# A change to a kernel

A Trainium2 kernel in Tile for eight cores. Each change is traced through the code before it is run; then its result is given, and at the end why.

## The inputs

From the reference program:

~~~python
D_MODEL = 1024
BATCH = 1
SEQ = 512
DEPTH = 1
CHUNK = 64
D_MIX = D_MODEL
HG_HEADS = 4
HG_DK = 128
HG_DV = 128
HG_WIDTH = HG_HEADS * HG_DV
AT_HEADS = 8
AT_DH = 64
AT_WIDTH = AT_HEADS * AT_DH
Q_RANK = 256
KV_RANK = 128
IDX_HEADS = 4
IDX_DH = 64
TOPK_MAX = 256
IN_SIZES = (
    HG_HEADS * HG_DK,
    HG_HEADS * HG_DK,
    HG_HEADS * HG_DV,
    HG_HEADS * HG_DV,
    Q_RANK,
    KV_RANK,
    IDX_DH,
    IDX_HEADS,
)
D_IN = sum(IN_SIZES)
IN_SPLITS = tuple(int(v) for v in np.cumsum(IN_SIZES)[:-1])
N_EXPERTS = 64
TOP_K = 8
N_GROUPS = 8
TOPK_GROUPS = 4
D_EXPERT = 256
D_SHARED = 256
ROUTED_SCALE = 2.5
ALPHA = (2.0 * DEPTH) ** 0.25
BETA = (8.0 * DEPTH) ** -0.25
LN_EPS = 1e-5
RMS_EPS = 1e-6
kernel_name = "hybrid_hgrn2_dsa_moe_deepnorm"
_drawn_inputs = setup_float32
def setup_float32(seed: int = 0) -> dict:
    key = jax.random.key(0)
    ks = jax.random.split(key, 32)
    f32 = jnp.float32
    L = DEPTH
    def nrm(k, shape, s):
        return jax.random.normal(k, shape, f32) * s
    return {
        "x": jax.random.normal(ks[0], (BATCH, SEQ, D_MODEL), f32),
        "w_in": nrm(ks[1], (L, D_MODEL, D_IN), D_MODEL ** -0.5),
        "hg_lb_logits": nrm(ks[2], (DEPTH + 1, HG_HEADS * HG_DK), 0.1),
        "hg_norm_g": 1.0 + nrm(ks[3], (L, HG_DV), 0.02),
        "q_norm_g": 1.0 + nrm(ks[4], (L, Q_RANK), 0.02),
        "w_q_up": nrm(ks[5], (L, Q_RANK, AT_WIDTH), Q_RANK ** -0.5),
        "w_qidx_up": nrm(ks[6], (L, Q_RANK, IDX_HEADS * IDX_DH), Q_RANK ** -0.5),
        "kv_norm_g": 1.0 + nrm(ks[7], (L, KV_RANK), 0.02),
        "w_kv_up": nrm(ks[8], (L, KV_RANK, 2 * AT_WIDTH), KV_RANK ** -0.5),
        "idx_ln_g": 1.0 + nrm(ks[9], (L, IDX_DH), 0.02),
        "idx_ln_b": nrm(ks[10], (L, IDX_DH), 0.02),
        "w_out": nrm(ks[11], (L, D_MIX, D_MODEL), BETA * D_MIX ** -0.5),
        "ln1_g": 1.0 + nrm(ks[12], (L, D_MODEL), 0.02),
        "ln1_b": nrm(ks[13], (L, D_MODEL), 0.02),
        "w_router": nrm(ks[14], (L, D_MODEL, N_EXPERTS), D_MODEL ** -0.5),
        "router_bias": nrm(ks[15], (L, N_EXPERTS), 0.01),
        "w_e_gate": nrm(ks[16], (L, N_EXPERTS, D_MODEL, D_EXPERT), D_MODEL ** -0.5),
        "w_e_up": nrm(ks[17], (L, N_EXPERTS, D_MODEL, D_EXPERT), D_MODEL ** -0.5),
        "w_e_down": nrm(ks[18], (L, N_EXPERTS, D_EXPERT, D_MODEL), BETA * D_EXPERT ** -0.5),
        "w_s_gate": nrm(ks[19], (L, D_MODEL, D_SHARED), D_MODEL ** -0.5),
        "w_s_up": nrm(ks[20], (L, D_MODEL, D_SHARED), D_MODEL ** -0.5),
        "w_s_down": nrm(ks[21], (L, D_SHARED, D_MODEL), BETA * D_SHARED ** -0.5),
        "ln2_g": 1.0 + nrm(ks[22], (L, D_MODEL), 0.02),
        "ln2_b": nrm(ks[23], (L, D_MODEL), 0.02),
    }
def setup_float32(seed=0):
    import zlib
    import numpy as np
    out = dict(_drawn_inputs(seed))
    spreads = {}
    factors = {'hg_lb_logits': 6.32,
     'hg_norm_g': 3.286,
     'kv_norm_g': 3.865,
     'ln2_g': 2.827,
     'ln2_b': 2.91}
    for name, (base, spread) in spreads.items():
        noise = np.random.default_rng([zlib.crc32(name.encode()), seed]).standard_normal(out[name].shape)
        drawn = base * np.exp(spread * noise) if base else spread * noise
        out[name] = __import__('jax').numpy.asarray(drawn.astype(out[name].dtype))
    for name, factor in factors.items():
        out[name] = (out[name] * factor).astype(out[name].dtype)
    return out
def setup_inputs():
    return {k: jnp.asarray(v).astype(jnp.bfloat16) for k, v in setup_float32(0).items()}
~~~

## The kernel

This version passes the check below. Parts that the changes do not touch are left out, as marked.

~~~python
import numpy as np
from concourse import mybir, bass
from concourse.kernels.custom_comms import mesh
dt = mybir.dt
A = mybir.AluOpType
AF = mybir.ActivationFunctionType
AX = mybir.AxisListType
ET = mybir.EngineType
F32, BF, F16, U32, I32, U8 = dt.float32, dt.bfloat16, dt.float16, dt.uint32, dt.int32, dt.uint8
GROUPS = [list(range(8))]
ALPHA = 2.0 ** 0.25
LN_EPS = 1e-5
RMS_EPS = 1e-6
NEG = -1e30
C = 104
NROW = 512 + 128
NEXTRA = (512 + C - 1) // C - 1
def input_shard_spec():
    e = ("core_a", "core_b", "hbm")
    return {
        "w_e_gate": (None, e, None, None),
        "w_e_up": (None, e, None, None),
        "w_e_down": (None, e, None, None),
    }
def kernel(tc, ins, outs):
    nc = tc.nc
    V, S, G, T, SP = nc.vector, nc.scalar, nc.gpsimd, nc.tensor, nc.sync
    out = outs[0]
    x = ins["x"]
    w_in = ins["w_in"]
    pid = nc.partition_id()
    head = nc.snap(pid // 2)
    hhalf = nc.snap(pid % 2)
    from contextlib import ExitStack
    ctx = ExitStack()
    with ctx:
        ctx.enter_context(nc.allow_non_contiguous_dma(reason="small parameter loads"))
        ctx.enter_context(nc.allow_low_precision("fp16 activations"))
        pool = ctx.enter_context(tc.sbuf_pool(name="sb", bufs=1))
        ring = ctx.enter_context(tc.sbuf_pool(name="ring", bufs=2))
        psp = ctx.enter_context(tc.psum_pool(name="ps", bufs=8))
        dram = ctx.enter_context(tc.tile_pool(name="dr", bufs=1, space=bass.MemoryType.DRAM))
        def ps(shape, dtype=F32, name="pt", tag="b"):
            return psp.tile(shape, dtype, tag=tag, name=name, bufs=6 if tag == "b" else 1)
        ALIAS = {}
        for tg, names in {
            "A0": "xT we6a", "A1": "w_dsa we6b", "A2": "kva we7a", "A3": "w_out pf",
            "B0": "rl lnp", "B1": "kkT w_r", "B2": "st oT",
            "C0": "xc oar xg4", "C1": "ef base", "C2": "l1 xg5", "C3": "l2 lnna xg6", "C4": "eq rr xg7",
            "C5": "bcs rr2", "C6": "zt lnnb", "C7": "w_q orow",
            "D0": "w_qup xg0", "D1": "w_kv xg1", "D2": "wqid gcp ye0", "D3": "wkv16 ye1", "D4": "w_f xgT0", "D5": "smask xgT1",
            "D6": "gg xg3", "D7": "kf xg2", "D8": "salibi oneh0", "D9": "xoT oneh1",
            "F0": "kn pb0 h16", "F1": "cn pb1 hT", "F8": "kinv pbT0", "F9": "qdec pbT1", "G1": "ktb kit scr1", "F3": "cm oa", "F5": "ckT on", "F6": "wk sg0", "F7": "scr sg1",
            "E0": "w_v ha0", "E1": "w_qidx ha1",
        }.items():
            for n in names.split():
                ALIAS[n] = tg
        def sb(shape, dtype, name):
            return pool.tile(shape, dtype, name=name, tag=ALIAS.get(name, name))
        def hold(dst, src):
            G.tensor_copy(dst, src)
        S.preload_act_table_set("natural_log_exp_and_others")
        xT = sb([128, 8, 512], BF, "xT")
        w_dsa = sb([128, 8, 452], BF, "w_dsa")
        S.dma_start(out=w_dsa[:], in_=w_in[0, :, 2048:2500].rearrange("(k p) c -> p k c", p=128))
        for j in range(4):
            SP.dma_start_transpose(out=xT[:, :, j * 128:(j + 1) * 128], in_=x[0, j * 128:(j + 1) * 128, :])
        w_q = sb([128, 8, 128], BF, "w_q")
        w_f = sb([128, 8, 128], BF, "w_f")
        w_v = sb([128, 8, 64], BF, "w_v")
        def colslice(c0, n):
            return w_in[0][:, bass.ds(c0, n)].rearrange("(k p) c -> p k c", p=128)
        qng = sb([128, 2], BF, "qng")
        S.dma_start(out=qng[:], in_=ins["q_norm_g"][0].rearrange("(k p) -> p k", p=128))
        ilng = sb([128, 2, 64], BF, "ilng")
        S.dma_start(out=ilng[:, 0, :], in_=ins["idx_ln_g"][0].partition_broadcast(128))
        S.dma_start(out=ilng[:, 1, :], in_=ins["idx_ln_b"][0].partition_broadcast(128))
        w_qidx = sb([128, 2, 256], BF, "w_qidx")
        SP.dma_start(out=w_qidx[:], in_=ins["w_qidx_up"][0].rearrange("(k p) c -> p k c", p=128))
        SP.dma_start(out=w_f[:], in_=colslice(512 + head * 128, 128))
        kvng = sb([128, 1], BF, "kvng")
        SP.dma_start(out=kvng[:], in_=ins["kv_norm_g"][0].rearrange("(p o) -> p o", o=1))
        lbl = sb([128, 2], BF, "lbl")
        SP.dma_start(out=lbl[:], in_=ins["hg_lb_logits"][:, bass.ds(head * 128, 128)].rearrange("l p -> p l"))
        w_kv = sb([128, 1024], BF, "w_kv")
        SP.dma_start(out=w_kv[:], in_=ins["w_kv_up"][0])
        SP.dma_start(out=w_v[:], in_=colslice(1024 + pid * 64, 64))
        SP.dma_start(out=w_q[:], in_=colslice(head * 128, 128))
        w_qup = sb([128, 2, 512], BF, "w_qup")
        SP.dma_start(out=w_qup[:], in_=ins["w_q_up"][0].rearrange("(k p) c -> p k c", p=128))
        hng = sb([64, 64], BF, "hng")
        SP.dma_start(out=hng[:], in_=ins["hg_norm_g"][0][bass.ds(hhalf * 64, 64)].partition_broadcast(64))
        w_g = sb([128, 8, 64], BF, "w_g")
        SP.dma_start(out=w_g[:], in_=colslice(1536 + pid * 64, 64))
        w_out = sb([128, 8, 1024], BF, "w_out")
        SP.dma_start(out=w_out[:], in_=ins["w_out"][0].rearrange("(k p) c -> p k c", p=128))
        xo = sb([128, 512], BF, "xo")
        rbias = sb([64, 64], BF, "rbias")
        w_sg = sb([128, 8, 256], BF, "w_sg")
        w_su = sb([128, 8, 256], BF, "w_su")
        w_sd = sb([128, 2, 1024], BF, "w_sd")
        lnp = w_r = None
        wg, wu, wd = [], [], []
        for e in range(6):
            t_ = sb([128, 3, 2048], BF, "wx%d" % e)
            wg.append(t_[:, 0, :])
            wu.append(t_[:, 1, :])
            wd.append(t_[:, 2, :])
        def load_expert(e, parts=(0, 1, 2), after=None):
            for i in parts:
                if after is not None:
                    hold((wg, wu, wd)[i][e][0:1, 0:1], after)
                n, t_, k = (("w_e_gate", wg, 8), ("w_e_up", wu, 8), ("w_e_down", wd, 2))[i]
                SP.dma_start(out=t_[e].rearrange("p (k f) -> p k f", k=k), in_=ins[n][0, e].rearrange("(k p) f -> p k f", p=128))
        for h in range(2):
            SP.dma_start(out=xo[64 * h:64 * h + 64, :], in_=x[0][bass.ds(pid * 64, 64), 512 * h:512 * h + 512])
        load_expert(0)
        load_expert(1)
        load_expert(2, (0,))
        def loads_after_oa():
            nonlocal lnp, w_r
            lnp = sb([128, 4, 512], BF, "lnp")
            w_r = sb([128, 8, 64], BF, "w_r")
            mk = oar[0:1, 0, 0:1]
            for i, t_ in enumerate((lnp[0:1, 0, 0:1], w_r[0:1, 0, 0:1], rbias[0:1, 0:1], w_sg[0:1, 0, 0:1], w_su[0:1, 0, 0:1], w_sd[0:1, 0, 0:1])):
                hold(t_, mk)
                if i == 3:
                    bog()
            for i, n in enumerate(("ln1_g", "ln1_b", "ln2_g", "ln2_b")):
                for h in range(2):
                    SP.dma_start(out=lnp[64 * h:64 * h + 64, i, :], in_=ins[n][0, 512 * h:512 * h + 512].partition_broadcast(64))
            SP.dma_start(out=w_r[:], in_=ins["w_router"][0].rearrange("(k p) c -> p k c", p=128))
            SP.dma_start(out=rbias[:], in_=ins["router_bias"][0].partition_broadcast(64))
            SP.dma_start(out=w_sg[:], in_=ins["w_s_gate"][0].rearrange("(k p) c -> p k c", p=128))
            SP.dma_start(out=w_su[:], in_=ins["w_s_up"][0].rearrange("(k p) c -> p k c", p=128))
            SP.dma_start(out=w_sd[:], in_=ins["w_s_down"][0].rearrange("(k p) c -> p k c", p=128))
            load_expert(2, (1, 2), after=mk)
            load_expert(3, after=mk)
            SP.dma_start(out=hD[512:640, :].bitcast(BF), in_=zt[:])
            w6a = sb([128, 2, 2048], BF, "we6a")
            w6b = sb([128, 2, 2048], BF, "we6b")
            w7a = sb([128, 2, 2048], BF, "we7a")
            for t_, l in ((w6a[:, 0, :], wg), (w6a[:, 1, :], wu), (w6b[:, 0, :], wd), (w6b[:, 1, :], wg), (w7a[:, 0, :], wu), (w7a[:, 1, :], wd)):
                l.append(t_)
        cw = sb([128, 512], BF, "cw")
        G.memset(cw[:], 1.0)
        pwm = ps([128, 512], name="pwm", tag="w")
        def warm(n, dep=None):
            l = cw[:, 0:16] if dep is None else dep
            for _ in range(n):
                if l.dtype == F32:
                    T.matmul(pwm[0:l.shape[-1], 0:128], lhsT=l, rhs=ident[:], start=True, stop=True)
                else:
                    T.matmul(pwm[0:l.shape[-1], :], lhsT=l, rhs=cw[0:l.shape[0], :], start=True, stop=True)
        warm(20)
        epsv = sb([128, 3], F32, "epsv")
        G.memset(epsv[:], 0.0)
        G.memset(epsv[:, 1:2], LN_EPS)
        mhalf = sb([128, 1], F32, "mhalf")
        G.memset(mhalf[:], -0.5)
        eps_ln = sb([128, 1], F32, "eps_ln")
        G.memset(eps_ln[:], LN_EPS)
        eps_rms = sb([128, 1], F32, "eps_rms")
        G.memset(eps_rms[:], RMS_EPS)
        hD = dram.tile([NROW, 1024], F16, name="hD")
        accD = dram.tile([NROW, 1024], BF, name="accD")
        zt = sb([128, 1024], BF, "zt")
        G.memset(zt[:], 0.0)
        ident = sb([128, 128], F32, "ident")
        G.memset(ident[:], 0.0)
        G.affine_select(out=ident[:], in_=ident[:], compare_op=A.not_equal, fill=1.0, base=0, pattern=[[-1, 128]], channel_multiplier=1)
        id16 = sb([128, 128], F16, "id16")
        G.tensor_copy(id16[:], ident[:])
        idbf = sb([128, 128], BF, "idbf")
        G.tensor_copy(idbf[:], ident[:])
        ones = sb([128, 128], F32, "ones")
        G.memset(ones[:], 1.0)
        swp = sb([128, 128], F32, "swp")
        G.tensor_copy(swp[:, 0:64], ident[:, 64:128])
        G.tensor_copy(swp[:, 64:128], ident[:, 0:64])
        dup = sb([128, 2, 64], F32, "dup")
        for a in range(2):
            G.tensor_tensor(out=dup[:, a, :], in0=ident[:, 0:64], in1=ident[:, 64:128], op=A.add)
        dupb = sb([128, 128], BF, "dupb")
        G.tensor_copy(dupb[:], dup[:].rearrange("p a q -> p (a q)"))
        avg = sb([128, 128], F32, "avg")
        G.tensor_tensor(out=avg[:], in0=ident[:], in1=swp[:], op=A.add)
        G.tensor_scalar(out=avg[:], in0=avg[:], scalar1=0.5, scalar2=1.0, op0=A.mult, op1=A.mult)
        ah = float(np.float16(ALPHA))
        alh = sb([128, 2, 128], F16, "alh")
        G.tensor_scalar(out=alh[:, 0, :], in0=ident[:], scalar1=ah, scalar2=1.0, op0=A.mult, op1=A.mult)
        G.tensor_scalar(out=alh[:, 1, :], in0=ident[:], scalar1=ALPHA - ah, scalar2=1.0, op0=A.mult, op1=A.mult)
        dif = sb([128, 128], F32, "dif")
        G.tensor_tensor(out=dif[:], in0=ident[:], in1=swp[:], op=A.subtract)
        G.tensor_scalar(out=dif[:], in0=dif[:], scalar1=0.5, scalar2=1.0, op0=A.mult, op1=A.mult)
        cmask = sb([128, 128], F32, "cmask")
        G.memset(cmask[:], 1.0)
        G.affine_select(out=cmask[:], in_=cmask[:], compare_op=A.is_ge, fill=0.0, base=0, pattern=[[1, 128]], channel_multiplier=-1)
        G.memset(cmask[0:64, 64:128], 0.0)
        cmask8 = sb([128, 4, 128], U8, "cmask8")
        for j in range(4):
            G.tensor_copy(cmask8[:, j, :], cmask[:])
        smask = sb([128, 8, 64], F32, "smask")
        G.memset(smask[:], 1.0)
        G.memset(smask[:, :, 0:1], 0.0)
        tab = sb([128, 8], F32, "tab")
        G.iota(tab[:], pattern=[[64, 8]], base=0, channel_multiplier=0, allow_small_or_imprecise_dtypes=True)
        p64 = sb([128, 1], F32, "p64")
# ... lines 209 to 221 left out
        G.memset(mneg[:], 0.0)
        cm = sb([128, 256], F32, "cm")
        G.tensor_scalar(out=cm[:], in0=keyi[:], scalar1=p64[:, 0:1], scalar2=64.0, op0=A.subtract, op1=A.is_ge)
        G.tensor_scalar(out=cm[:], in0=cm[:], scalar1=NEG, scalar2=0.0, op0=A.mult, op1=A.add)
        ktb = sb([128, 256], F32, "ktb")
        G.tensor_scalar(out=ktb[:], in0=keyi[:], scalar1=-1e-30, scalar2=0.0, op0=A.mult, op1=A.add)
        G.tensor_tensor(out=cm[:], in0=cm[:], in1=ktb[:], op=A.add)
        salibi = sb([128, 4, 128], F16, "salibi")
        for p in range(4):
# ... lines 231 to 245 left out
        xoT = sb([128, 8, 128], BF, "xoT")
        kn = sb([128, 4, 128], F16, "kn")
        cn = sb([128, 4, 128], F16, "cn")
        kst = sb([128, 4, 6], F32, "kst")
        kmv = sb([128, 4, 2], F32, "kmv")
# ... lines 251 to 266 left out
        rl = sb([128, 4, 256], F32, "rl")
        scr = sb([128, 256], F32, "scr")
        pk = []
        def proj_k(hf):
            p = ps([128, 2, 192], name="pkv")
            for j in range(2):
                for k in range(8):
                    T.matmul(p[:, j, :], lhsT=xT[:, k, (2 * hf + j) * 128:(2 * hf + j + 1) * 128], rhs=w_dsa[:, k, 256:448], start=(k == 0), stop=(k == 7))
            pk.append(p)
        def kstats(hf):
            for j in (2 * hf, 2 * hf + 1):
                V.bn_stats(kst[:, j, :], pk[hf][:, j % 2, 128:192])
            for j in (2 * hf, 2 * hf + 1):
                V.bn_aggr(kmv[:, j, :], kst[:, j, :])
            c = slice(2 * hf, 2 * hf + 2)
            S.activation(out=krs[:, c], in_=kmv[:, c, 1], func=AF.Ln, bias=eps_ln[:])
            S.activation(out=krs[:, c], in_=krs[:, c], func=AF.Exp, scale=-0.5)
        def knorm(hf):
            c = slice(2 * hf, 2 * hf + 2)
            for j in (2 * hf, 2 * hf + 1):
                V.tensor_scalar(out=kf[:, j, :], in0=pk[hf][:, j % 2, 128:192], scalar1=kmv[:, j, 0:1], scalar2=krs[:, j:j + 1], op0=A.subtract, op1=A.mult)
            V.tensor_tensor(out=kf[:, c, :], in0=kf[:, c, :], in1=ilng[:, 0:1, :].to_broadcast([128, 2, 64]), op=A.mult)
            V.tensor_tensor(out=kf[:, c, :], in0=kf[:, c, :], in1=ilng[:, 1:2, :].to_broadcast([128, 2, 64]), op=A.add)
        def ksplit(hf):
            c = slice(2 * hf, 2 * hf + 2)
            S.copy(kn[:, c, 0:64], kf[:, c, :])
            V.tensor_tensor(out=kn[:, c, 64:128], in0=kf[:, c, :], in1=kn[:, c, 0:64], op=A.subtract)
        def ktr(hf):
            for j in (2 * hf, 2 * hf + 1):
                T.transpose(pkt[:, j * 128:(j + 1) * 128], kn[:, j, :], id16[:])
        proj_k(0)
        for a in range(2):
# ... lines 299 to 355 left out
        l2 = sb([128, 512], F32, "l2")
        for p in range(2):
            pl = ps([128, 2, 256], name="pl")
            for i in range(2):
                for qq, st_ in ((qih, 0), (qil, 1)):
                    for h in range(2):
                        T.matmul(pl[64 * h:64 * h + 64, i, :], lhsT=qq[:, 2 * p + i, :], rhs=kkT[:, 256 * h:256 * h + 256], start=(st_ == 0), stop=(st_ == 1))
            S.activation(out=rl[:, 2 * p:2 * p + 2, :], in_=pl[:], func=AF.Relu)
        S.activation(out=ef[:], in_=xc[:], func=AF.Exp, scale=-1.0)
        S.activation(out=l1[:], in_=ef[:], func=AF.Ln, bias=1.0)
        S.activation(out=l2[:], in_=ef[:], func=AF.Ln, bias=1.0, scale=lb)
        G.tensor_tensor(out=l2[:], in0=l2[:], in1=l1[:], op=A.subtract)
        G.tensor_tensor(out=xc[:], in0=xc[:], in1=l1[:], op=A.add)
        acc_ = cm
        for h in range(4):
            dst = scr if h == 3 else sb([128, 256], F32, "wk" if h % 2 == 0 else "scr1")
            V.scalar_tensor_tensor(out=dst[:], in0=rl[:, h, :], scalar=widx[:, h:h + 1], in1=acc_[:], op0=A.mult, op1=A.add)
            acc_ = dst
        wk = sb([128, 256], F32, "wk")
        srt = sb([128, 16, 8], F32, "srt")
        bcs = sb([128, 512], F32, "bcs")
        eq = sb([128, 512], F32, "eq")
        kinv = sb([128, 512], BF, "kinv")
        qdec = sb([128, 512], BF, "qdec")
        plast = sb([128, 8], F32, "plast")
        v16 = sb([128, 4, 64], F16, "v16")
        ckT = sb([128, 512], F16, "ckT")
        kva = sb([128, 8, 512], F16, "kva")
        kT, va = kva[:, 0:4, :], kva[:, 4:8, :]
        kit = sb([128, 4, 128], BF, "kit")
        st = sb([128, 8, 64], BF, "st")
        oa = sb([64, 8, 128], F16, "oa")
        oar = sb([64, 8, 128], F16, "oar")
        gg = sb([64, 512], F32, "gg")
        H = {}
        def b0():
            pqh = H["pqh"] = ps([128, 512], name="pqh")
            for k in range(8):
                T.matmul(pqh[:], lhsT=w_q[:, k, :], rhs=xT[:, k, :], start=(k == 0), stop=(k == 7))
            S.activation(out=eq[:], in_=pqh[:], func=AF.Exp, scale=-1.0)
            S.activation(out=eq[:], in_=eq[:], func=AF.Ln, bias=1.0)
            pv = H["pv"] = ps([128, 4, 64], name="pv")
            for j in range(4):
                for k in range(8):
                    T.matmul(pv[:, j, :], lhsT=xT[:, k, j * 128:(j + 1) * 128], rhs=w_v[:, k, :], start=(k == 0), stop=(k == 7))
            S.copy(v16[:], pv[:])
            pgt = H["pgt"] = ps([64, 8, 64], name="pgt")
            for c in range(8):
                for k in range(8):
                    T.matmul(pgt[:, c, :], lhsT=xT[:, k, c * 64:(c + 1) * 64], rhs=w_g[:, k, :], start=(k == 0), stop=(k == 7))
            for j in range(4):
                S.activation(out=junk[:], in_=pk[j // 2][:, j % 2, 0:128], func=AF.Square, accum_out=css[:, j:j + 1])
            S.activation(out=crs[:], in_=css[:], func=AF.Ln, scale=1.0 / 128, bias=eps_rms[:])
            S.activation(out=crs[:], in_=crs[:], func=AF.Exp, scale=-0.5)
            for j in range(4):
                S.activation(out=cn[:, j, :], in_=pk[j // 2][:, j % 2, 0:128], func=AF.Copy, scale=crs[:, j:j + 1])
        def b1():
            pct = ps([128, 512], F16, name="pct")
            for j in range(4):
                T.transpose(pct[:, j * 128:(j + 1) * 128], cn[:, j, :], id16[:])
            S.copy(ckT[:], pct[:])
        def bkt(ps_):
            for p in ps_:
                t_ = ps([128, 512], name="pkk")
                T.matmul(t_[:], lhsT=wkv16[:, p * 128:(p + 1) * 128], rhs=ckT[:], start=True, stop=True)
                S.copy(kT[:, p, :], t_[:])
        def b3():
            V.tensor_tensor_scan(out=bcs[:], data0=smask[:].rearrange("p a b -> p (a b)"), data1=l2[:], initial=0.0, op0=A.mult, op1=A.add)
            G.tensor_tensor(out=xc[:], in0=xc[:], in1=bcs[:], op=A.add)
            G.tensor_tensor(out=eq[:], in0=bcs[:], in1=eq[:], op=A.subtract)
        def b4():
            S.activation(out=kinv[:], in_=xc[:], func=AF.Exp, scale=-1.0, bias=ln1mlb)
            S.activation(out=plast[:], in_=bcs[:, 63::64], func=AF.Exp)
            pkx = ps([128, 4, 128], BF, name="pkx")
            for j in range(4):
                T.transpose(pkx[:, j, :], kinv[:, j * 128:(j + 1) * 128], idbf[:])
            bds()
            S.copy(kit[:], pkx[:])
            S.activation(out=eq[:], in_=eq[:], func=AF.Exp)
            H["pg"] = (ps([128, 4, 64], name="pg0"), ps([128, 4, 64], name="pg1"))
            for c in range(8):
                h = c % 2
                T.matmul(H["pg"][h][:, c // 2, :], lhsT=kit[64 * h:64 * h + 64, c // 2, :], rhs=v16[64 * h:64 * h + 64, c // 2, :], start=True, stop=True)
        def b6():
            V.tensor_tensor(out=qdec[:], in0=eq[:], in1=H["pqh"][:], op=A.mult)
        def b7():
            H["ts"] = sb([128, 64], F32, "ts_")
            V.tensor_copy(H["ts"][:], H["pg"][0][:, 0, :])
            psx = H["psx"] = ps([128, 4, 128], name="psx")
            for j in range(4):
                T.matmul(psx[:, j, :], lhsT=kinv[:, j * 128:(j + 1) * 128], rhs=qdec[:, j * 128:(j + 1) * 128], start=True, stop=True)
        def bt(c):
            S.activation(out=st[:, c, :], in_=H["ts"][:], func=AF.Copy, scale=plast[:, c - 1:c])
            if c < 7:
                nt = ring.tile([128, 64], F32, name="nt")
                V.scalar_tensor_tensor(out=nt[:], in0=H["ts"][:], scalar=plast[:, c - 1:c], in1=H["pg"][c % 2][:, c // 2, :], op0=A.mult, op1=A.add)
                H["ts"] = nt
        def bcp():
            V.copy_predicated(sc16[:], cmask8[:], H["psx"][:])
        def bva(js):
            for j in js:
                t_ = ps([128, 512], name="pvv")
                T.matmul(t_[:], lhsT=ckT[:, j * 128:(j + 1) * 128], rhs=wkv16[:, 512:1024], start=True, stop=True)
                S.copy(va[:, j, :], t_[:])
        def bqd():
            pq = ps([128, 4, 64], name="pq")
            for p in range(4):
                for k in range(2):
                    T.matmul(pq[:, p, :], lhsT=w_qup[:, k, p * 128:(p + 1) * 128], rhs=cqh[:, k, :], start=(k == 0), stop=(k == 1))
            for a in range(2):
                S.activation(out=qbd[64 * a:64 * a + 64, :, 64 * a:64 * a + 64], in_=pq[64 * a:64 * a + 64, :, :], func=AF.Copy, scale=-0.125)
        def bgt():
            pgt = H["pgt"]
            S.activation(out=gg[:], in_=pgt[:].rearrange("p c v -> p (c v)"), func=AF.Exp, scale=-1.0)
            S.activation(out=gg[:], in_=gg[:], func=AF.Ln, bias=1.0)
            S.activation(out=gg[:], in_=gg[:], func=AF.Exp, scale=-1.0)
        def bgg():
            gcp = sb([64, 512], F32, "gcp")
            S.copy(gcp[:], H["pgt"][:].rearrange("p c v -> p (c v)"))
            G.tensor_tensor(out=gg[:], in0=gg[:], in1=gcp[:], op=A.mult)
            G.tensor_tensor(out=oa[:, :, 64:128], in0=gg[:].rearrange("p (c v) -> p c v", c=8), in1=hng[:].unsqueeze(1).to_broadcast([64, 8, 64]), op=A.mult)
        def bpo():
            po = ps([64, 8, 64], name="po")
            for c in range(8):
                T.matmul(po[:, c, :], lhsT=sc16[:, c // 2, 64 * (c % 2):64 * (c % 2) + 64], rhs=v16[:, c // 2, :], start=True, stop=(c == 0))
                if c:
                    T.matmul(po[:, c, :], lhsT=qdec[:, c * 64:(c + 1) * 64], rhs=st[:, c, :], start=False, stop=True)
            S.copy(oa[:, :, 0:64], po[:])
            mesh.tile_mesh_alltoall_device(tc, oar[:], oa[:], replica_groups=GROUPS)
            loads_after_oa()
        ors = sb([64, 4], F32, "ors")
        on = sb([64, 4, 128], F16, "on")
        og = sb([64, 4, 128], F16, "og")
        def bog():
            for h in range(4):
                G.tensor_tensor(out=og[:, h, :].rearrange("p (a c) -> p a c", a=2), in0=oar[:, 2 * h:2 * h + 2, 0:64], in1=oar[:, 2 * h:2 * h + 2, 64:128], op=A.mult)
        def bsq():
            for h in range(4):
                S.activation(out=junk[0:64, :].rearrange("p (a c) -> p a c", a=2), in_=oar[:, 2 * h:2 * h + 2, 0:64], func=AF.Square, accum_out=ors[:, h:h + 1])
            S.activation(out=ors[:], in_=ors[:], func=AF.Ln, scale=1.0 / 128, bias=eps_rms[0:64])
            S.activation(out=ors[:], in_=ors[:], func=AF.Exp, scale=-0.5)
            for h in range(4):
                S.activation(out=on[:, h, :], in_=og[:, h, :], func=AF.Copy, scale=ors[:, h:h + 1])
        pS = []
        def pre(p):
            t_ = ps([128, 512], name="pS")
            T.matmul(t_[:], lhsT=salibi[:, p, :], rhs=dist[:], start=True, stop=False)
            T.matmul(t_[:], lhsT=qbd[:, p, :], rhs=kT[:, p, :], start=False, stop=False)
            pS.append(t_)
        def bds():
            for h in range(2):
                q = slice(64 * h, 64 * h + 64)
                S.activation(out=dist[q, 256 * h:256 * h + 256], in_=keyi[q], func=AF.Abs, bias=qpos[q, 0:1])
        bg = {0: [b0], 1: [b1, b3], 2: [b4], 4: [bgt], 6: [b6, bgg, lambda: bkt((0, 1))], 7: [b7, lambda: bt(1)],
              8: [lambda: bt(2), lambda: bkt((2, 3)), bcp], 9: [lambda: bt(3), lambda: bt(4)], 10: [lambda: bt(5), lambda: bt(6)],
              11: [lambda: bt(7), bpo, bqd, lambda: bva((0, 1, 2, 3))], 12: [lambda: pre(0)], 13: [lambda: pre(1), lambda: pre(2)]}
        cur = scr
        for r in range(16):
            V.max(out=srt[:, r, :], in_=cur[:])
            if r < 15:
                V.match_replace(out=wk[:], in_to_replace=srt[:, r, :], in_values=cur[:], imm_value=-3e38)
            cur = wk
            for fn in bg.get(r, ()):
                fn()
        srtf = srt[:].rearrange("p a b -> p (a b)")
        psw = ps([128, 128], name="psw")
        T.matmul(psw[:], lhsT=swp[:], rhs=srtf, start=True, stop=True)
        pre(3)
        pm = ps([128, 512], name="pm", tag="pm")
        for i in range(2):
            for h in range(2):
                T.matmul(pm[64 * h:64 * h + 64, :], lhsT=alh[:, i, 64 * h:64 * h + 64], rhs=xo[:], start=(i == 0), stop=False)
        bsq()
        mrg = sb([128, 128], F32, "mrg")
        V.scalar_tensor_tensor(out=mrg[:], in0=srtf, scalar=-1e29, in1=psw[:, ::-1], op0=A.max, op1=A.max)
        thr = sb([128, 1], F32, "thr")
        V.tensor_reduce(out=thr[:], in_=mrg[:], op=A.min, axis=AX.X)
        for h in range(2):
            q = slice(64 * h, 64 * h + 64)
            V.tensor_scalar(out=mneg[q, 256 * h:256 * h + 256], in0=scr[q], scalar1=thr[q, 0:1], scalar2=-NEG, op0=A.is_lt, op1=A.mult)
        oT = sb([128, 8, 64], F16, "oT")
        nm = sb([128, 4], F32, "nm")
        sm = sb([128, 4], F32, "sm")
        rsm = sb([128, 4], F32, "rsm")
        warm(2)
        for p in range(4):
            T.matmul(pS[p][:], lhsT=dupb[:], rhs=mneg[:], start=False, stop=True)
        pot = ps([128, 4, 64], F16, name="pot")
        for h in range(4):
            T.transpose(pot[:, h, :], on[:, h, :], id16[0:64, 0:64])
        S.copy(oT[:, 0:4, :], pot[:])
        pbs, ppts, pbTs, povs = {}, {}, {}, {}
        def amax(p):
            V.tensor_reduce(out=nm[:, p:p + 1], in_=pS[p][:], op=A.min, axis=AX.X)
        def aexp(p):
            pb = pbs[p] = sb([128, 512], F16, "pb%d" % (p % 2))
            S.activation(out=pb[:], in_=pS[p][:], func=AF.Exp, bias=nm[:, p:p + 1], scale=-1.0, accum_out=sm[:, p:p + 1])
        def anrm(p):
            pb = pbs[p]
            V.reciprocal(out=rsm[:, p:p + 1], in_=sm[:, p:p + 1])
            V.tensor_scalar(out=pb[:], in0=pb[:], scalar1=rsm[:, p:p + 1], scalar2=0.0, op0=A.mult, op1=A.add)
        def atr(p):
            ppt = ppts[p] = ps([128, 4, 128], F16, name="ppt")
            for j in range(4):
                T.transpose(ppt[:, j, :], pbs[p][:, j * 128:(j + 1) * 128], id16[:])
        def acp(p):
            pbT = pbTs[p] = sb([128, 4, 128], F16, "pbT%d" % (p % 2))
            (S.copy if p == 3 else V.tensor_copy)(pbT[:], ppts[p][:])
        def apv(p):
            pov = povs[p] = ps([128, 128], name="pov")
            for j in range(4):
                T.matmul(pov[:], lhsT=va[:, j, p * 128:(p + 1) * 128], rhs=pbTs[p][:, j, :], start=(j == 0), stop=(j == 3))
        def aot(p):
            for a in range(2):
                cp = V.tensor_copy if p == 2 or (p == 3 and a) else S.copy
                cp(oT[64 * a:64 * a + 64, 4 + p, :], povs[p][64 * a:64 * a + 64, 64 * a:64 * a + 64])
        def aop(k):
            for h in range(2):
                T.matmul(pm[64 * h:64 * h + 64, :], lhsT=oT[:, k, :], rhs=w_out[:, k, 512 * h:512 * h + 512], start=False, stop=(k == 7))
        for fn, p in ((amax, 0), (aexp, 0), (amax, 1), (aexp, 1), (aop, 0), (aop, 1), (anrm, 0), (atr, 0), (amax, 2), (aexp, 2), (aop, 2), (aop, 3),
                      (acp, 0), (apv, 0), (anrm, 1), (atr, 1), (aot, 0), (amax, 3), (aexp, 3), (acp, 1), (apv, 1), (aop, 4), (anrm, 2), (atr, 2), (aot, 1),
                      (anrm, 3), (acp, 2), (atr, 3), (apv, 2), (aop, 5), (acp, 3), (aot, 2), (apv, 3), (aop, 6), (aot, 3), (aop, 7)):
            fn(p)
        def layer_norm(rr, gi, dst, tagn):
            cs = (slice(0, 512),) if gi == 0 else (slice(0, 256), slice(256, 512))
            stt = sb([128, len(cs), 6], F32, "lnst" + tagn)
            mv = sb([128, 2], F32, "lnmv" + tagn)
            for i, c in enumerate(cs):
                V.bn_stats(stt[:, i, :], rr[:, c])
            V.bn_aggr(mv[:], stt[:])
            pst = ps([128, 4], name="pst" + tagn)
            T.matmul(pst[:, 0:2], lhsT=avg[:], rhs=mv[:], start=True, stop=True)
            T.matmul(pst[:, 2:3], lhsT=dif[:], rhs=mv[:, 0:1], start=True, stop=True)
            if gi == 0:
                warm(4)
            ms = sb([128, 4], F32, "lnms" + tagn)
            V.tensor_tensor(out=ms[:, 0:3], in0=pst[:, 0:3], in1=epsv[:], op=A.add)
            nrm = sb([128, 512], F32, "lnn" + tagn)
            V.scalar_tensor_tensor(out=ms[:, 3:4], in0=ms[:, 2:3], scalar=ms[:, 2:3], in1=ms[:, 1:2], op0=A.mult, op1=A.add)
            if gi == 0:
                S.activation(out=ms[:, 3:4], in_=ms[:, 3:4], func=AF.Ln)
                S.activation(out=ms[:, 3:4], in_=ms[:, 3:4], func=AF.Exp, scale=-0.5)
            else:
                G.tensor_tensor(out=ms[:, 3:4], in0=ms[:, 3:4], in1=mhalf[:], op=A.pow)
            for c in cs:
                V.scalar_tensor_tensor(out=nrm[:, c], in0=rr[:, c], scalar=ms[:, 0:1], in1=lnp[:, gi, c], op0=A.subtract, op1=A.mult)
            for c in cs:
                V.scalar_tensor_tensor(out=dst[:, c], in0=nrm[:, c], scalar=ms[:, 3:4], in1=lnp[:, gi + 1, c], op0=A.mult, op1=A.add)
        h16 = sb([128, 512], F16, "h16")
        layer_norm(pm[:], 0, h16[:], "a")
        hloc = hD[0:512, :]
        mesh.tile_mesh_allgather_device(tc, hloc, h16[:], "R (h t) c -> S (R t) (h c)", sizes={"h": 2}, replica_groups=GROUPS)
        pht = ps([128, 4, 128], F16, name="pht")
        for j in range(4):
            T.transpose(pht[:, j, :], h16[:, j * 128:(j + 1) * 128], id16[:])
        hT = sb([128, 8, 64], F16, "hT")
        for h in range(2):
            (V.tensor_copy, S.copy)[h](hT[:, 4 * h:4 * h + 4, :], pht[:, :, 64 * h:64 * h + 64])
        G.tensor_scalar(out=zt[0:1, 0:1], in0=hT[0:1, 7, 0:1], scalar1=0.0, scalar2=0.0, op0=A.mult, op1=A.mult)
        for j in range(5):
            SP.dma_start(out=accD[j * 128:(j + 1) * 128, :], in_=zt[:])
        prt = ps([64, 64], name="prt")
        for k in range(8):
            T.matmul(prt[:], lhsT=hT[:, k, :], rhs=w_r[:, k, :], start=(k == 0), stop=(k == 7))
        psg = ps([128, 2, 64], name="psg")
        psu = ps([128, 2, 64], name="psu")
        for (pp, ww) in ((psg, w_sg), (psu, w_su)):
            for f in range(2):
                for k in range(8):
                    T.matmul(pp[:, f, :], lhsT=ww[:, k, f * 128:(f + 1) * 128], rhs=hT[:, k, :], start=(k == 0), stop=(k == 7))
        rsc = sb([64, 64], F32, "rsc")
        S.activation(out=rsc[:], in_=prt[:], func=AF.Exp, scale=-1.0)
        V.tensor_scalar(out=rsc[:], in0=rsc[:], scalar1=1.0, scalar2=3e38, op0=A.add, op1=A.min)
        V.reciprocal(out=rsc[:], in_=rsc[:])
        rss = sb([64, 8, 8], F32, "rss")
        rssf = rss[:].rearrange("p g c -> p (g c)")
        V.tensor_tensor(out=rssf, in0=rsc[:], in1=rbias[:], op=A.add)
        gtop = sb([64, 8, 8], F32, "gtop")
        for g in range(8):
            V.max(out=gtop[:, g, :], in_=rss[:, g, :])
        gsc = sb([64, 12], F32, "gsc")
        G.memset(gsc[:, 8:12], 3e37)
        V.tensor_tensor(out=gsc[:, 0:8], in0=gtop[:, :, 0], in1=gtop[:, :, 1], op=A.add)
        m8 = sb([64, 8], F32, "m8")
        gr = sb([64, 12], F32, "gr")
        V.max(out=m8[:], in_=gsc[:])
        sgs = sb([128, 2, 64], F32, "sgs")
        S.activation(out=sgs[:], in_=psg[:], func=AF.Silu)
        sact = sb([128, 2, 64], F16, "sact")
        V.tensor_tensor(out=sact[:], in0=sgs[:], in1=psu[:], op=A.mult)
        warm(7)
        psd = ps([128, 512], name="psd")
        for h in range(2):
            for f in range(2):
                T.matmul(psd[64 * h:64 * h + 64, :], lhsT=sact[:, f, :], rhs=w_sd[:, f, 512 * h:512 * h + 512], start=(f == 0), stop=(f == 1))
        V.match_replace(out=gr[:], in_to_replace=m8[:], in_values=gsc[:], imm_value=-3e38)
        V.tensor_scalar(out=gr[:], in0=gr[:], scalar1=-2e38, scalar2=NEG, op0=A.is_gt, op1=A.mult)
        V.tensor_tensor(out=rss[:], in0=rss[:], in1=gr[:, 0:8].unsqueeze(2).to_broadcast([64, 8, 8]), op=A.add)
        V.max(out=m8[:], in_=rssf)
        rmr = sb([64, 64], F32, "rmr")
        V.match_replace(out=rmr[:], in_to_replace=m8[:], in_values=rssf, imm_value=-3e38)
        gat = sb([64, 64], F32, "gat")
        V.scalar_tensor_tensor(out=gat[:], in0=rmr[:], scalar=-2e38, in1=rsc[:], op0=A.is_lt, op1=A.mult)
        gsm = sb([64, 1], F32, "gsm")
        V.reduce_sum(out=gsm[:], in_=gat[:], axis=AX.X)
        V.reciprocal(out=gsm[:], in_=gsm[:])
        gout = sb([64, 8, 8], F32, "gout")
        V.tensor_scalar(out=gout[:].rearrange("p g c -> p (g c)"), in0=gat[:], scalar1=gsm[:, 0:1], scalar2=2.5, op0=A.mult, op1=A.mult)
        gin = sb([64, 8, 8], F32, "gin")
        mesh.tile_mesh_alltoall_device(tc, gin[:], gout[:], replica_groups=GROUPS)
        mk2 = sb([1, 2], F32, "mk2")
        V.tensor_copy(mk2[:, 0:1], gout[0:1, 0, 0:1])
        V.tensor_copy(mk2[:, 1:2], mk2[:, 0:1])
        load_expert(4, after=mk2[:, 1:2])
        warm(4)
        tri2 = sb([64, 2, 64], BF, "tri2")
        G.memset(tri2[:], 1.0)
        for a in range(2):
            G.affine_select(out=tri2[:, a, :], in_=tri2[:, a, :], compare_op=A.is_ge, fill=0.0, base=0, pattern=[[1, 64]], channel_multiplier=-1)
        onesb = sb([64, 128], BF, "onesb")
        G.memset(onesb[:], 1.0)
        dup64 = sb([64, 2, 64], F32, "dup64")
        for a in range(2):
            G.tensor_copy(dup64[:, a, :], ident[0:64, 0:64])
        rst = sb([64, 8, 8], F32, "rst")
        G.memset(rst[:], 1.0)
        G.memset(rst[:, :, 0:1], 0.0)
        iot = sb([128, C], F16, "iot")
        G.iota(iot[:], pattern=[[1, C]], base=1, channel_multiplier=0, allow_small_or_imprecise_dtypes=True)
        lim = sb([1, NEXTRA], F32, "lim")
        G.iota(lim[:], pattern=[[C, NEXTRA]], base=C, channel_multiplier=0, allow_small_or_imprecise_dtypes=True)
        tokm = sb([128, 4], F32, "tokm")
        G.iota(tokm[:], pattern=[[128, 4]], base=-511, channel_multiplier=1, allow_small_or_imprecise_dtypes=True)
        slotc = sb([128, 1], F32, "slotc")
        G.iota(slotc[:], pattern=[[0, 1]], base=512, channel_multiplier=1, allow_small_or_imprecise_dtypes=True)
        ppos = ps([128, 64], name="ppos")
        pgat = ps([128, 64], name="pgat")
        T.matmul(pgat[:], lhsT=dup64[:].rearrange("p a t -> p (a t)"), rhs=gin[:].rearrange("p r e -> p (r e)"), start=True, stop=True)
        vals = sb([128, 4, 8, 2], F16, "vals")
        for a in range(2):
            q = slice(64 * a, 64 * a + 64)
            S.copy(vals[q, :, :, 1], pgat[q].rearrange("p (j a e) -> p j a e", j=4, a=2)[:, :, a, :])
        gme = sb([64, 8, 8], F32, "gme")
        gmb = sb([64, 8, 8], BF, "gmb")
        V.tensor_scalar(out=gme[:], in0=gin[:].rearrange("p r e -> p e r"), scalar1=0.0, scalar2=1.0, op0=A.is_gt, op1=A.mult)
        V.tensor_scalar(out=gmb[:], in0=gin[:], scalar1=0.0, scalar2=1.0, op0=A.is_gt, op1=A.mult)
        cumr = sb([64, 8, 8], F32, "cumr")
# ... lines 703 to 712 left out
        V.tensor_tensor(out=vals[:, :, :, 0], in0=tokm[:].unsqueeze(2).to_broadcast([128, 4, 8]), in1=posm[:], op=A.subtract)
        warm(4)
        psl = ps([C, 8, 2], name="psl", tag="pm")
        idx = sb([C, 8], U32, "idx")
# ... lines 717 to 720 left out
        def one_hot(e, buf):
            oneh = onehs[e] = sb([128, 4, C], F16, "oneh%d" % (buf % 2))
            V.tensor_tensor(out=oneh[:], in0=iot[:].unsqueeze(1).to_broadcast([128, 4, C]), in1=posm[:, :, e:e + 1].to_broadcast([128, 4, C]), op=A.is_equal)
        def slot_mm(e):
            for j in range(4):
                T.matmul(psl_[0][:, e, :], lhsT=onehs[e][:, j, :], rhs=vals[:, j, e, :], start=(j == 0), stop=(j == 3))
        def take_slots(e, buf, idx, gsl):
            V.tensor_tensor(out=idx[:, e:e + 1], in0=psl_[0][:, e, 0:1], in1=slotc[0:C, :], op=A.add)
            V.tensor_copy(gsl[:, e:e + 1], psl_[0][:, e, 1:2])
            xg = sb([C, 1024], F16, "xg%d" % buf)
            G.indirect_dma_start(out=xg[:], out_offset=None, in_=hD[:, :], in_offset=bass.IndirectOffsetOnAxis(ap=idx[:, e:e + 1], axis=0))
            return xg
        def gather_t(e):
            pxt = ps([128, 8, C], F16, name="pxt")
            for k in range(8):
                T.transpose(pxt[:, k, :], xgs[e][:, k * 128:(k + 1) * 128], id16[0:C, 0:C])
            xgT = sb([128, 8, C], F16, "xgT%d" % (e % 2))
            V.tensor_copy(xgT[:], pxt[:])
            return xgT
        def gu_part(e, xgT, pgu, q):
            ww = (wg, wu)[q // 2]
            f = q % 2
            for k in range(8):
                T.matmul(pgu[:, q, :], lhsT=ww[e][:, k * 256 + f * 128:k * 256 + (f + 1) * 128], rhs=xgT[:, k, :], start=(k == 0), stop=(k == 7))
        def gu_mm(e, xgT):
            pgu = ps([128, 4, C], name="pgu")
            for q in range(4):
                gu_part(e, xgT, pgu, q)
            return pgu
        def gu_act(e, pgu):
            sg = sb([128, 2, C], F32, "sg%d" % (e % 2))
            S.activation(out=sg[:], in_=pgu[:, 0:2, :], func=AF.Silu)
            ha = sb([128, 2, C], F16, "ha%d" % (e % 2))
            V.tensor_tensor(out=ha[:], in0=sg[:], in1=pgu[:, 2:4, :], op=A.mult)
            return ha
        def gate_up(e, xgT):
            return gu_act(e, gu_mm(e, xgT))
        def down(e, ha, buf, gsl=gsl):
            ye = sb([C, 1024], BF, "ye%d" % buf)
            for h in range(2):
                pd = ps([C, 512], name="pd")
                for f in range(2):
                    T.matmul(pd[:], lhsT=ha[:, f, :], rhs=wd[e][:, f * 1024 + 512 * h:f * 1024 + 512 * h + 512], start=(f == 0), stop=(f == 1))
                if h:
                    V.tensor_scalar(out=ye[:, 512:1024], in0=pd[:], scalar1=gsl[:, e:e + 1], scalar2=0.0, op0=A.mult, op1=A.add)
                else:
                    S.activation(out=ye[:, 0:512], in_=pd[:], func=AF.Copy, scale=gsl[:, e:e + 1])
            return ye
        def scatter(e, ye, idx=idx):
            G.indirect_dma_start(out=accD[:, :], out_offset=bass.IndirectOffsetOnAxis(ap=idx[:, e:e + 1], axis=0), in_=ye[:], in_offset=None, compute_op=A.add)
        T_ = {}
        one_hot(0, 0)
        for e in range(8):
            slot_mm(e)
            if e < 4:
                warm(1, onehs[e][:, 0, 0:16])
            if e < 7:
                one_hot(e + 1, e + 1)
# ... lines 779 to 783 left out
        load_expert(5, after=T_[1][0:1, 0, 0:1])
# ... lines 785 to 787 left out
        for e in range(8):
# ... lines 789 to 802 left out
            if e == 1:
                base = sb([128, 512], F16, "base")
                V.scalar_tensor_tensor(out=base[:], in0=h16[:], scalar=ALPHA, in1=psd[:], op0=A.mult, op1=A.add)
            if e == 2:
                pcnt = ps([1, 64], name="pcnt", tag="pm")
# ... lines 808 to 829 left out
        scatter(7, ye)
        warm(15, ye[0:C, 0:16])
        region.close()
        region.enter_context(tc.manual_schedule(engines={ET.PE, ET.Activation, ET.DVE}))
# ... lines 834 to 853 left out
~~~

## The check

Each version is built for the chip and then run in the instruction-level simulator with its race detector on. The run must end, and the outputs must be finite and agree with the reference within bounds. A version can fail by a data race, a semaphore race, a deadlock, NaN or inf, wrong values, a read of memory that it has not written, or a refusal by the build. The simulator fills memory that was never written with NaN and refuses most reads of bytes that still belong to an earlier tile. Tile gives a tile its slot at its first write; tiles of one tag take their slots in the order in which the code first writes them, while other ready work may be reordered; a deadlock over slots is found when the kernel is built.

## Change 1, to the kernel above

~~~diff
--- before.py
+++ after.py
@@ -50,7 +50,7 @@
             "C5": "bcs rr2", "C6": "zt lnnb", "C7": "w_q orow",
             "D0": "w_qup xg0", "D1": "w_kv xg1", "D2": "wqid gcp ye0", "D3": "wkv16 ye1", "D4": "w_f xgT0", "D5": "smask xgT1",
             "D6": "gg xg3", "D7": "kf xg2", "D8": "salibi oneh0", "D9": "xoT oneh1",
-            "F0": "kn pb0 h16", "F1": "cn pb1 hT", "F8": "kinv pbT0", "F9": "qdec pbT1", "G1": "ktb kit scr1", "F3": "cm oa", "F5": "ckT on", "F6": "wk sg0", "F7": "scr sg1",
+            "F0": "kn pb0 h16", "F1": "cn pb1 hT", "F8": "kinv on pbT0", "F9": "qdec pbT1", "G1": "ktb kit scr1", "F3": "cm oa", "F5": "ckT", "F6": "wk sg0", "F7": "scr sg1",
             "E0": "w_v ha0", "E1": "w_qidx ha1",
         }.items():
             for n in names.split():
@@ -508,7 +508,7 @@
                 S.activation(out=dist[q, 256 * h:256 * h + 256], in_=keyi[q], func=AF.Abs, bias=qpos[q, 0:1])
         bg = {0: [b0], 1: [b1, b3], 2: [b4], 4: [bgt], 6: [b6, bgg, lambda: bkt((0, 1))], 7: [b7, lambda: bt(1)],
               8: [lambda: bt(2), lambda: bkt((2, 3)), bcp], 9: [lambda: bt(3), lambda: bt(4)], 10: [lambda: bt(5), lambda: bt(6)],
-              11: [lambda: bt(7), bpo, bqd, lambda: bva((0, 1, 2, 3))], 12: [lambda: pre(0)], 13: [lambda: pre(1), lambda: pre(2)]}
+              11: [lambda: bt(7), bpo, bqd], 12: [lambda: pre(0), lambda: pre(1)], 13: [lambda: pre(2), lambda: pre(3)]}
         cur = scr
         for r in range(16):
             V.max(out=srt[:, r, :], in_=cur[:])
@@ -520,12 +520,12 @@
         srtf = srt[:].rearrange("p a b -> p (a b)")
         psw = ps([128, 128], name="psw")
         T.matmul(psw[:], lhsT=swp[:], rhs=srtf, start=True, stop=True)
-        pre(3)
         pm = ps([128, 512], name="pm", tag="pm")
         for i in range(2):
             for h in range(2):
                 T.matmul(pm[64 * h:64 * h + 64, :], lhsT=alh[:, i, 64 * h:64 * h + 64], rhs=xo[:], start=(i == 0), stop=False)
         bsq()
+        bva((0, 1))
         mrg = sb([128, 128], F32, "mrg")
         V.scalar_tensor_tensor(out=mrg[:], in0=srtf, scalar=-1e29, in1=psw[:, ::-1], op0=A.max, op1=A.max)
         thr = sb([128, 1], F32, "thr")
@@ -537,13 +537,13 @@
         nm = sb([128, 4], F32, "nm")
         sm = sb([128, 4], F32, "sm")
         rsm = sb([128, 4], F32, "rsm")
-        warm(2)
         for p in range(4):
             T.matmul(pS[p][:], lhsT=dupb[:], rhs=mneg[:], start=False, stop=True)
         pot = ps([128, 4, 64], F16, name="pot")
         for h in range(4):
             T.transpose(pot[:, h, :], on[:, h, :], id16[0:64, 0:64])
         S.copy(oT[:, 0:4, :], pot[:])
+        bva((2, 3))
         pbs, ppts, pbTs, povs = {}, {}, {}, {}
         def amax(p):
             V.tensor_reduce(out=nm[:, p:p + 1], in_=pS[p][:], op=A.min, axis=AX.X)
~~~

### Trace

1. Hunks in order.
- ALIAS: `on` moves from tag F5 (with `ckT`) to F8, now `kinv on pbT0`; F5 holds `ckT` alone.
- `bg`: `bva` leaves round 11; `pre(0)`, `pre(1)` run at round 12 and `pre(2)`, `pre(3)` at round 13. PSUM tag b.
- After `psw`: `pre(3)` is removed, and `bva((0, 1))` follows `bsq()`.
- `warm(2)` is removed; `bva((2, 3))` follows `S.copy(oT[:, 0:4, :], pot[:])`.

2. Sizes in F8. `kinv` is [128,512] BF, 1024 B per partition. `on` is [64,4,128] F16, 512 elements, 1024 B. `pbT0` is [128,4,128] F16, 1024 B. Neither tag grows, so the SBUF total is unchanged.

3. F8 order. `kinv` is first written in `b4` (round 2). It is read there by the `pkx` transposes and last in `b7` (round 7) by the `psx` matmuls. `on` is first written in `bsq`, after the loop. Could calling `sb(..., "on")` before the loop claim the slot ahead of `kinv`? No: the slot comes at the first write, and the first writes run `kinv`, `on`, `pbT0`, `pbT2`. The last reader of `kinv` is PE work of round 7 that waits for nothing of `on`, so `on` gets its slot.

4. `on` to `pbT0`. The only readers of `on` are the four `T.transpose(pot[:, h, :], on[:, h, :], ...)`. `acp(0)` writes `pbT0` later, after `atr(0)`. The transposes precede it on PE and wait for nothing of `acp`. No cycle.

5. `ckT` now lives past the first write of `on`, since `bva` reads `lhsT=ckT[...]` after `bsq`. Under the old alias `on` would wait for `ckT`, whose last reader comes after `on` is needed. In the changed table F5 has one name, so `ckT` keeps its bytes through `bva((2, 3))`.

6. Other operands of the late `bva`. `wkv16` shares D3 with `ye1`, which is first written in the expert phase. `va` lies in `kva` (A2), followed by `we7a`. `loads_after_oa` calls `sb` for `we7a` inside `bpo`, before these writes to `va`. That call writes nothing; it appends views. The fill of experts 6 and 7 is in left-out lines, in or after the expert section, past `apv(3)`. The old `bva` also came after `bpo` in the round 11 list, and the access history of `kva` covers all its readers.

7. Is `va` whole before use? `bva((0, 1))` writes j=0,1 and `bva((2, 3))` writes j=2,3. `apv(0)` reads `va[:, j, ...]` for j=0..3 and is traced after both. All four slices are written under the same name.

8. PSUM tag b, six banks. By round 11 `pg0` and `pg1` end with `bt(7)`, while `po` and `pq` end with ScalarE copies. Then `pS0`, `pS1` (round 12) and `pS2`, `pS3` (round 13) take four banks until their `aexp`. `psw` is the fifth, `pvv0` the sixth. `pvv1` needs a bank back: `psw` is released by `mrg` on VectorE, which reads only `srtf` and `psw`; `pvv0` by its `S.copy`. Could `mrg` sit behind `pvv1`? It uses nothing of `bva`, and `bva` issues nothing on VectorE, so no.

9. The next takers are `pot`, `pvv2`, `pvv3`, `ppt0`. With four `pS` live, two banks rotate. `pot` waits for `on` and is freed by the `oT` copy; `pvv2` takes the other bank, and `pvv3` follows either copy. `ppt0` follows those, with `pS0` freed by `aexp(0)`. PE issues `dupb` matmuls into all `pS` before `pot`; they need `mneg`, from `thr` and `scr`, independent of `bva`. No cycle even in strict program order.

10. ScalarE. The `pvv0` copy stands behind `bsq`, which waits for `oar` and `og`. The all-to-all needs `oa`, filled in `bpo` and by GpSimd in `bgg`. `og` comes from `bog` inside `loads_after_oa`. None of these reads `va` or a `pvv` bank, so the wait ends.

11. `pre(3)` operands. `kT[:, 3, :]` comes from `bkt((2, 3))` at round 8, `qbd` from `bqd` at round 11, `dist` from `bds` at round 2, and `salibi` from setup; `oneh0` (D8) comes far later. In each `pS` bank the first matmul has `start=True`, the rest `start=False`. The Trainium skill's PSUM page says `first_mm` clears only its own bank and quadrants. `pvv` and `psw` use other banks, so the open sums survive.

12. `warm(2)` wrote only `pwm` and carried no data or wait for others. Its removal affects timing alone. The arithmetic of `va`, `on` and the scores is unchanged.

13. Weighing. The riskiest access is the late read of `ckT` and write of `va` with `on` alive. The alias line `"F5": "ckT"` and the first-write order in F8 close it; bank pressure closes through `mrg`. Left-out lines touch only the `we7a` load. The forecast is a pass.

Verdict before the run: it passes the check (chance of passing: 90 in 100).

### Result

The version passed the check.

## Why change 1 passed

A near version deadlocked:

~~~text
concourse.bass_interp.DeadlockException: Deadlock detected!
Tile pf_2424 (needed by I-2427, InstRemoteDMABroadcastHostgenTriggerAnt from custom_comms/mesh.py::135) is waiting for a slot of tag 'A3' of pool 'sb' (bufs=1); all of that tag's slots are held by w_out_177.
Tile on_535 (needed by I-864, InstActivation from kernel.py::498) is waiting for a slot of tag 'F5' of pool 'sb' (bufs=1); all of that tag's slots are held by ckT_527.
If the tiles on a line above must be live at the same time, raise bufs= for their tag or give some of them another tag.
[cut]
~~~

From that version to this one:

~~~diff
--- before.py
+++ after.py
@@ -51,5 +51,5 @@
             "D0": "w_qup xg0", "D1": "w_kv xg1", "D2": "wqid gcp ye0", "D3": "wkv16 ye1", "D4": "w_f xgT0", "D5": "smask xgT1",
             "D6": "gg xg3", "D7": "kf xg2", "D8": "salibi oneh0", "D9": "xoT oneh1",
-            "F0": "kn pb0 h16", "F1": "cn pb1 hT", "F8": "kinv pbT0", "F9": "qdec pbT1", "G1": "ktb kit scr1", "F3": "cm oa", "F5": "ckT on", "F6": "wk sg0", "F7": "scr sg1",
+            "F0": "kn pb0 h16", "F1": "cn pb1 hT", "F8": "kinv on pbT0", "F9": "qdec pbT1", "G1": "ktb kit scr1", "F3": "cm oa", "F5": "ckT", "F6": "wk sg0", "F7": "scr sg1",
             "E0": "w_v ha0", "E1": "w_qidx ha1",
         }.items():
~~~

The late reads of `ckT` are the place to break. `bva((2, 3))` is written after `bsq()`, which first writes `on`, and after the transposes of `on` into `pot`. The line that keeps this right is the alias entry `"F8": "kinv on pbT0"`, with `"F5": "ckT"` alone. In F8, `on` needs only the end of `kinv`, whose last reader is the `psx` matmul of round 7.

The near version differs only in that alias line, with `ckT on` sharing F5 and `kinv pbT0` in F8. Its message says `on_535`, needed by the activation I-864, waits for tag F5, held by `ckT_527`. The cycle follows from the code: `ckT` is free only after the `pvv` matmuls of `bva((2, 3))`. Those tiles have tag b and take their banks after `pot`, and `pot` is filled by transposes that read `on`. The deciding rule is Tile's: a slot is given at first write, in code order within a tag.

The line about `pf_2424` and `w_out_177` is likely a consequence, since the `aop` reads of `w_out` lie behind the blocked work. The earlier kernel could share F5 because all of `bva` ran in round 11, before `bsq()`. The near version was stopped at build, so nothing of it reaches a chip.

The trace in hindsight. The forecast was right, and step 5 decided it. Step 3 lists "`pbT2`": no such name exists, since `"pbT%d" % (p % 2)` gives `pbT0` again for p=2. Step 8 says "`pg0` and `pg1` end with `bt(7)`": under `if c < 7`, `bt(7)` reads neither; the last reads are `bt(5)` for `pg1` and `bt(6)` for `pg0`, in round 10. Step 13 says "Left-out lines touch only the `we7a` load": the allocation and filling of `wkv16` and the allocation of `qbd` are also not printed. Step 6 guessed where the experts 6 and 7 are loaded. The pass settles for this build and simulation that neither that load nor the rotation of the two spare banks closes a cycle.

To carry over. When reads of a tile are moved later, check every name that shares its tag: if the next name's first write, or a tile that depends on it, must come before the moved reads, the single slot deadlocks unless the alias is changed or `bufs=` is raised for the tag too.
